# A change to a kernel

A Trainium2 kernel in Tile. Each change is traced through the code before it is run; then its result is given, and at the end why.

## The inputs

From the reference program:

~~~python
D_MODEL = 1024
BATCH = 1
SEQ = 256
DEPTH = 1
D_MIX = 512
N_BRANCH = 3
GLA_HEADS = 4
GLA_DK = 64
GLA_DV = 128
GLA_RANK = 16
GLA_TAU = 16.0
GLA_CHUNK = 64
POOL_WINDOWS = (2, 4, 8, 16)
POOL_GROUPS = 4
POOL_GC = D_MIX // POOL_GROUPS
MOBA_HEADS = 8
MOBA_DH = D_MIX // MOBA_HEADS
MOBA_BLOCK = 256
MOBA_TOPK = 3
MOBA_QBLOCK = 128
D_FF = -(-8 * D_MODEL // (3 * 256)) * 256
EPS = 1e-6
NEG = -1e30
IN_SIZES = (GLA_HEADS * GLA_DK, GLA_HEADS * GLA_DK, GLA_HEADS * GLA_DV, GLA_RANK,
            GLA_HEADS * GLA_DV, D_MIX, D_MIX, D_MIX, D_MIX, N_BRANCH * D_MODEL)
D_IN = sum(IN_SIZES)
D_FF_2 = 2816
HEAD_DIM = 64
NSA_HEADS = 8
NSA_KV_GROUPS = 2
NSA_HPG = NSA_HEADS // NSA_KV_GROUPS
CMP_BLOCK = 32
CMP_STRIDE = 16
CMP_HIDDEN = 256
SEL_BLOCK = 64
SEL_TOP_N = 16
SEL_Q_BLOCK = 64
WINDOW = 512
WIN_Q_BLOCK = 128
FOX_HEADS = 8
FOX_Q_BLOCK = 128
MEM_LEN = 256
MEM_HEADS = 4
MEM_HEAD_DIM = D_MODEL // MEM_HEADS
NUM_BUCKETS = 32
MAX_DISTANCE = 128
RMS_EPS = 1e-6
def setup_inputs(seed=0):
    out = dict(first_inputs(seed))
    for name, value in second_inputs(seed + 1).items():
        if name != "x":
            out[name + "_2"] = value
    return out
def setup_inputs(seed=0):
    import zlib
    import numpy as np
    out = dict(_drawn_inputs(seed))
    spreads = {}
    factors = {'gla_b_g': 2.933,
     'ffn1_norm_2': 8.0,
     'mix_norm_2': 8.0,
     'cmp_pos_k_2': 8.0,
     'cmp_pos_v_2': 3.42,
     'mem_q_norm_2': 8.0,
     'mem_kv_norm_2': 8.0,
     'ffn2_norm_2': 23.991,
     'final_norm_2': 8.378}
    for name, (base, spread) in spreads.items():
        noise = np.random.default_rng([zlib.crc32(name.encode()), seed]).standard_normal(out[name].shape)
        drawn = base * np.exp(spread * noise) if base else spread * noise
        out[name] = __import__('jax').numpy.asarray(drawn.astype(out[name].dtype))
    for name, factor in factors.items():
        out[name] = (out[name] * factor).astype(out[name].dtype)
    return out
~~~

## The kernel

This version passes the check below. Parts that the changes do not touch are left out, as marked.

~~~python
from contextlib import ExitStack
import numpy as np
import concourse.bacc as bacc
import concourse.bass as bass
import concourse.tile as tile
from concourse import mybir
from concourse.bass_utils import run_bass_kernel_spmd
F32 = mybir.dt.float32
F32R = mybir.dt.float32r
U32 = mybir.dt.uint32
AF = mybir.ActivationFunctionType
OP = mybir.AluOpType
AX = mybir.AxisListType
PSUM = bass.MemoryType.PSUM
T = 256
D = 1024
KD = D // 128
FF = 2816
EPS = 1e-6
NEG = -1e30
WT = 2080
WP = 520
WB = 14
HF = 6
HC = 8
GLA_SLOTS = (128, 1, 2, 4, 8, 16, 32, 64, 129)
NCMP = 15
POOL_WINDOWS = (2, 4, 8, 16)
def t5_bucket(n):
    n = np.asarray(n)
    nf = np.maximum(n, 1).astype(np.float32)
    large = 16 + (np.log(nf / np.float32(16)) / np.float32(np.log(8.0)) * np.float32(16)).astype(np.int32)
    return np.where(n < 16, np.maximum(n, 0), np.minimum(large, 31))
# ... lines 34 to 65 left out
    cols = np.concatenate([np.arange(128), np.arange(256)])[None, :]
# ... lines 67 to 92 left out
def build(nc, tc, I, out, stop=None, taps=None):
    es = ExitStack()
    with es:
        _build(nc, tc, I, out, es, stop, taps or {})
def _build(nc, tc, I, out, es, stop, taps):
    P = lambda name, bufs=1, **kw: es.enter_context(tc.tile_pool(name=name, bufs=bufs, **kw))
# ... lines 99 to 101 left out
    hp = P("h")
# ... lines 103 to 106 left out
    mm = nc.tensor.matmul
    vec, act, pool = nc.vector, nc.scalar, nc.gpsimd
    def tap(name, ap):
        if name in taps:
            nc.sync.dma_start(taps[name], ap)
    def dram2(x):
        return x[0] if len(x.shape) == 3 else x
    def bcast(x, n, off=0, parts=128):
        return bass.AP(tensor=x.tensor, offset=x.offset + off, ap=[[0, parts], [1, n]])
    ident = cp.tile([128, 128], F32, name="ident")
    half = cp.tile([128, 1], F32, name="half")
    one = cp.tile([128, 1], F32, name="one")
    vec.memset(half, -0.5)
    vec.memset(one, 1.0)
    x = xp.tile([128, 2, D], F32, name="x")
# ... lines 122 to 124 left out
    def norm_w(src, eng=nc.sync):
        t = sm.tile([128, D], F32, name="nw", tag="nw", bufs=2)
        eng.dma_start(t, bcast(src, D))
        return t
    nw0 = norm_w(I["norm_mix_pre"], nc.scalar)
    nc.scalar.dma_start(ident, I["ident"])
    def split(src, a, b, pairs=False):
        n = a * b
        raw = wp.tile([128, WT], F32, name="raw", tag="raw", bufs=3)
# ... lines 134 to 146 left out
        for a0 in range(0, a, na):
            m = na * b
            H = wp.tile([128, WP], F32R, name="wh", tag="wh", bufs=WB)
            L = wp.tile([128, WP], F32R, name="wl", tag="wl", bufs=WB)
# ... lines 151 to 163 left out
        return parts
    def wsubs(w, c0, n, K=KD, pairs=False):
        w = dram2(w)
        ks = min(K, WT // n)
        if K % ks:
            ks = K // 2
        v = w.rearrange("(k p) n -> p k n", p=128)
        return [(k0 + a0, na, H, L) for k0 in range(0, K, ks)
                for a0, na, H, L in split(v[:, k0:k0 + ks, c0:c0 + n], ks, n, pairs)]
    def mm3(ps, lh, ll, rh, rl, first, last):
        mm(ps, lh, rh, start=first, stop=False)
        mm(ps, lh, rl, start=False, stop=False)
        mm(ps, ll, rh, start=False, stop=last)
    def acc(n=512):
        return pacc.tile([128, 512], F32, name="acc", tag="acc", bufs=4)
    def tok_half(subs, n, hT, t, off=0):
        ps = acc()
        hH, hL = hT
        tot = sum(s[1] for s in subs)
        ts = slice(t * 128, t * 128 + 128)
        for k0, ks, H, L in subs:
            for k in range(ks):
                kk = k0 + k
                mm3(ps[:, :n], hH[:, kk, ts], hL[:, kk, ts], H[:, k, off:off + n], L[:, k, off:off + n],
                    kk == 0, kk == tot - 1)
        return ps
    def tok(w, c0, n, hT, evac, K=KD, subs=None):
        subs = subs or wsubs(w, c0, n, K)
        for t in range(2):
            evac(t, tok_half(subs, n, hT, t))
        return subs
    def stat(subs, sel, hT):
        ps = acc()
        hH, hL = hT
        tot = sum(s[1] for s in subs)
        for k0, ks, H, L in subs:
            for k in range(ks):
                kk = k0 + k
                mm3(ps[:, :256], sel(H[:, k]), sel(L[:, k]), hH[:, kk, :], hL[:, kk, :], kk == 0, kk == tot - 1)
        return ps[:, :256]
    def cols(j):
        return lambda w: w[:, j * 128:j * 128 + 128]
    def rsqrt(out, v):
        return pool.tensor_tensor(out, v, half.to_broadcast(list(v.shape)), op=OP.pow)
    def mean_sq(parts):
        m = sm.tile([128, 2], F32, name="ms", tag="ms", bufs=4)
        for i, p in enumerate(parts):
            sq = junk([128, 512], "sq")
            act.activation(sq, p, AF.Square, scale=1.0 / 32.0, accum_out=m[:, i:i + 1])
        return m
    def rstd_of(m, out=None):
        v = sm.tile([128, 1], F32, name="var", tag="var", bufs=4)
        vec.tensor_scalar(v, m[:, 0:1], m[:, 1:2], EPS, op0=OP.add, op1=OP.add)
        if out is None:
            out = sm.tile([128, 1], F32, name="rstd", tag="rstd", bufs=4)
        rsqrt(out, v)
        return out
    def halves(a):
        return [a[:, 0:512], a[:, 512:1024]]
    def hl_from(ps, H, L, scale=None):
        if scale is None:
            a = act.activation(H, ps, AF.Copy)
            v = vec.tensor_tensor(L, ps, H.bitcast(F32), op=OP.subtract)
        else:
            a = act.activation(H, ps, AF.Copy, scale=scale)
            v = vec.scalar_tensor_tensor(L, ps, scale, H.bitcast(F32), op0=OP.mult, op1=OP.subtract)
        return a, v
    hold = {"free": 0, "count": 0, "ins": ()}
    def hold_splits(ins, free, count):
        hold.update(free=free, count=count, ins=ins)
    def split_order(st):
        if hold["free"] > 0:
            hold["free"] -= 1
        elif hold["count"] > 0:
            hold["count"] -= 1
            for i in hold["ins"]:
                st.enter_context(tc.issue_after(i.ins))
    def tp_bank():
        return psc.tile([128, 512], F32, name="tp", tag="tp", bufs=2)
    def transposed(src, t, H, L, k0=0, scale=None):
        n = src.shape[-1] // 128
        for g in range(0, n, 4):
            tp = tp_bank()
            for k in range(4):
                last = nc.tensor.transpose(tp[:, k * 128:k * 128 + 128], src[:, (g + k) * 128:(g + k + 1) * 128],
                                           ident)
            ts = slice(t * 128, t * 128 + 128)
            hl = hl_from(tp.rearrange("p (k t) -> p k t", k=4), H[:, k0 + g:k0 + g + 4, ts],
                         L[:, k0 + g:k0 + g + 4, ts], scale)
        return last, hl
    def hT_tiles(k=KD):
        return (hp.tile([128, k, T], F32R, name="hH", tag="h8", bufs=4),
                hp.tile([128, k, T], F32R, name="hL", tag="h8", bufs=4))
    def small_T(ap, n):
        return (ap.tile([128, 4, T], F32R, name="oH", tag="oT", bufs=n),
                ap.tile([128, 4, T], F32R, name="oL", tag="oT", bufs=n))
    def junk(shape, name):
        return sm.tile(shape, F32, name=name, tag="junk", bufs=3)
    def wide(name):
        return hp.tile([128, 2, D], F32, name=name, tag="h8", bufs=4)
    def norm_half(src, nw, t, hT):
        r = rstd_of(mean_sq(halves(src)))
        y = junk([128, D], "y")
        for c, (yc, sc, wc) in enumerate(zip(halves(y), halves(src), halves(nw))):
            vec.scalar_tensor_tensor(yc, sc, r, wc, op0=OP.mult, op1=OP.mult)
            transposed(yc, t, hT[0], hT[1], k0=c * 4)
    def norm_hT(src, nw):
        hT = hT_tiles()
        for t in range(2):
            norm_half(src[:, t], nw, t, hT)
        return hT
    def scaled_hT(src, nw, free, count):
        hT = hT_tiles()
        rs = sm.tile([128, 2], F32, name="rs", tag="rs", bufs=2)
# ... lines 278 to 287 left out
    def post_norm(t, ps, nw):
        r = rstd_of(mean_sq(ps))
        y = junk([128, D], "py")
        for p, yc, xc, wc in zip(ps, halves(y), halves(x[:, t]), halves(nw)):
            vec.scalar_tensor_tensor(yc, p, r, wc, op0=OP.mult, op1=OP.mult)
            vec.tensor_tensor(xc, xc, yc, op=OP.add)
    def ffn(src, nw, wg, wu, wd, post, fill=None):
        hT, rs = scaled_hT(src, nw, HF, HC)
        KF = FF // 128
        with tc.tile_pool(name="ffn", bufs=1) as fp:
# ... lines 298 to 301 left out
            def flush():
                while late:
                    late.pop(0)()
            for c0 in range(0, FF, 512):
                n = min(512, FF - c0)
                nk = n // 128
                H = fp.tile([128, nk, T], F32R, name="pH%d" % c0)
                L = fp.tile([128, nk, T], F32R, name="pL%d" % c0)
# ... lines 310 to 312 left out
                for t in range(2):
                    ps = tok_half(sg, n, hT, t)
                    flush()
                    g = fp.tile([128, 512], F32, name="g", tag="g", bufs=4)
# ... lines 317 to 324 left out
                    def tail(g=gs[t], t=t, n=n, nk=nk, H=H, L=L):
                        tp = tp_bank()
                        for k in range(nk):
                            nc.tensor.transpose(tp[:, k * 128:k * 128 + 128], g[:, k * 128:k * 128 + 128], ident)
                        ts = slice(t * 128, t * 128 + 128)
                        hl_from(tp[:, :n].rearrange("p (k t) -> p k t", k=nk), H[:, :, ts], L[:, :, ts])
# ... lines 331 to 350 left out
    def out_proj(w, hT, post):
        ps = [[None, None], [None, None]]
        subs = [wsubs(w, c * 512, 512) for c in range(2)]
        for c in range(2):
            for t in range(2):
                ps[t][c] = tok_half(subs[c], 512, hT, t)
        for t in range(2):
            post(t, ps[t])
    def add_half(scale):
        def post(t, ps):
            for c in range(2):
                cs = slice(c * 512, c * 512 + 512)
                vec.scalar_tensor_tensor(x[:, t, cs], ps[c], scale, x[:, t, cs], op0=OP.mult, op1=OP.add)
        return post
    def heads_attn(ap, q, k, v, bias, n=8):
        o = [acc(), acc()]
        sums = ap.tile([128, 2, 8], F32, name="sums", tag="sums", bufs=2)
        for h in range(n):
            sc = psc.tile([128, 512], F32, name="sc", tag="sc", bufs=2)
# ... lines 370 to 372 left out
            s = ap.tile([128, 384], F32, name="s", tag="as", bufs=2)
            bias(h, s, sc)
            nm = ap.tile([128, 2], F32, name="nm", tag="nm", bufs=3)
# ... lines 376 to 382 left out
            pT = ap.tile([128, 384], F32, name="pT", tag="apT", bufs=2)
# ... lines 384 to 392 left out
    def log_sigmoid(ap, z, n, tag):
        m = junk([128, 2, n], "lsm")
        vec.scalar_tensor_tensor(m, z, -1.0, z, op0=OP.mult, op1=OP.min)
        act.activation(m, m, AF.Exp)
        act.activation(m, m, AF.Ln, bias=one)
        vec.scalar_tensor_tensor(m, z, 0.0, m, op0=OP.min, op1=OP.subtract)
        return m
    def gated(ap, m, th, y, first, eng):
        if first:
            vec.scalar_tensor_tensor(m, th, 1.0, y, op0=OP.add, op1=OP.mult)
        else:
            tmp = junk([128, 512], "gtmp")
            vec.scalar_tensor_tensor(tmp, th, 1.0, y, op0=OP.add, op1=OP.mult)
            return eng.tensor_tensor(m, m, tmp, op=OP.add)
    def block1_mixer():
        hT = norm_hT(x, nw0)
        w_in = I["w_in"]
        with tc.tile_pool(name="b1", bufs=1) as ap, ExitStack() as gs:
            gp = gs.enter_context(tc.tile_pool(name="b1g", bufs=1))
            lev_f = wp.tile([128, WT], F32, name="levf", tag="raw", bufs=3)[:, :9 * 128]
            nc.sync.dma_start(lev_f, I["levels"])
            lev = gp.tile([128, 9 * 128], F32R, name="lev")
            lmask = gp.tile([128, 7, 64], F32, name="lmask")
            nc.sync.dma_start(lmask, I["level_mask"].rearrange("p (l n) -> p l n", l=7))
            wg2 = gp.tile([33, 256], F32, name="wg2")
# ... lines 418 to 420 left out
            g1 = gp.tile([33, T], F32, name="g1")
            vec.memset(g1, 0.0)
            vec.memset(g1[32:33], 1.0)
            gnw = gp.tile([128, 128], F32, name="gnw")
# ... lines 425 to 431 left out
            for t in range(2):
                ps = psc.tile([128, 512], F32, name="lg", tag="tp", bufs=2)
# ... lines 434 to 436 left out
            gH = gp.tile([128, 2, 256], F32R, name="gH")
            gL = gp.tile([128, 2, 256], F32R, name="gL")
            hl_from(g, gH, gL)
            gq = gp.tile([128, 2, T], F32, name="gq")
            gk = gp.tile([128, 2, T], F32, name="gk")
# ... lines 442 to 448 left out
            gv = gp.tile([128, 2, 512], F32, name="gv")
            def ev(t, ps):
                act.activation(gv[:, t], ps, AF.Copy)
            tok(w_in, 512, 512, hT, ev)
            AT = gp.tile([128, 4, 3, 128], F32, name="AT")
            for j in range(2):
                f = wide("f").rearrange("p a (s t) -> p a s t", s=8)
                for t in range(2):
                    for c in range(2):
                        ps = psc.tile([128, 512], F32, name="dl", tag="tp", bufs=2)
# ... lines 459 to 469 left out
                for e in range(2):
                    h = 2 * j + e
                    rs = slice(e * 64, e * 64 + 64)
                    dg = psc.tile([128, 512], F32, name="dg", tag="sc", bufs=2)
# ... lines 474 to 480 left out
                    for t in range(2):
                        lp = psc.tile([128, 512], F32, name="lp", tag="sc", bufs=2)
# ... lines 483 to 492 left out
            sr = gp.tile([128, 2, 512], F32, name="sr")
            def ev(t, ps):
                th = junk([128, 512], "th")
                act.activation(th, ps, AF.Tanh, scale=0.5)
                vec.scalar_tensor_tensor(sr[:, t], th, 1.0, ps, op0=OP.add, op1=OP.mult)
                srv = sr[:, t].rearrange("p (h d) -> p h d", h=4)
                pool.tensor_tensor(srv, srv, gnw[:, None, :].to_broadcast([128, 4, 128]), op=OP.mult)
            tok(w_in, 1040, 512, hT, ev)
            oa = small_T(ap, 2)
            for t in range(2):
# ... lines 503 to 512 left out
                ss = gp.tile([128, 4], F32, name="gss", tag="gss", bufs=2)
                vec.tensor_reduce(ss, sq, axis=AX.X, op=OP.add)
                vec.tensor_scalar(ss, ss, 1.0 / 128.0, EPS, op0=OP.mult, op1=OP.add)
                r = gp.tile([128, 4], F32, name="grs", tag="grs", bufs=2)
                rsqrt(r, ss)
                ya = junk([128, 512], "ya")
                for h in range(4):
                    hs = slice(h * 128, h * 128 + 128)
                    vec.scalar_tensor_tensor(ya[:, hs], o[:, hs], r[:, h:h + 1], sr[:, t, hs], op0=OP.mult,
                                             op1=OP.mult)
                transposed(ya, t, oa[0], oa[1])
                tap("gla%d" % t, ya)
            ths = {}
            def gates(bs, c):
                for b in bs:
                    th = ap.tile([128, 2, 512], F32, name="gth%d%d" % (b, c), tag="gth", bufs=4)
                    ths[b, c] = th
                    def ev(t, ps):
                        act.activation(th[:, t], ps, AF.Tanh, scale=0.5)
                    tok(w_in, 3600 + b * D + c * 512, 512, hT, ev)
            gates([1, 0, 2], 0)
            gs.close()
            bp = gs.enter_context(tc.tile_pool(name="b1m", bufs=1))
            dist = bp.tile([128, 384], F32, name="dist")
            nc.sync.dma_start(dist, I["dist"])
            braw = wp.tile([128, WT], F32, name="band", tag="raw", bufs=3)
# ... lines 539 to 542 left out
            psl = bp.tile([128, 4], F32, name="psl")
            with nc.allow_non_contiguous_dma("small vector"):
                nc.sync.dma_start(psl, I["pool_scale"][0].rearrange("(g p) -> p g", p=128))
            u = junk([128, 2, 512], "u")
            def ev(t, ps):
                act.activation(u[:, t], ps, AF.Copy)
            tok(w_in, 1552, 512, hT, ev)
            ob = small_T(bp, 4)
            for g in range(4):
                cs = slice(g * 128, g * 128 + 128)
                ps = psc.tile([128, 512], F32, name="pl", tag="tp", bufs=2)
                mm(ps[:, 0:256], u[:, 0, cs], band[:, g, 0:256], start=True, stop=False)
# ... lines 555 to 557 left out
                ps2 = psc.tile([128, 512], F32, name="pl2", tag="tp", bufs=2)
                mm(ps2[:, 0:256], pw[:, g], pg, start=True, stop=True)
                hl_from(ps2[:, 0:256], ob[0][:, g], ob[1][:, g], psl[:, g:g + 1])
            mq = bp.tile([128, 4, T], F32, name="mq")
            mk = bp.tile([128, 4, T], F32, name="mk")
            sub = wsubs(w_in, 2064, 512)
            for j in range(4):
                ps = stat(sub, cols(j), hT)
                act.activation(mq[:, j], ps, AF.Copy, scale=0.125)
            sub = wsubs(w_in, 2576, 512)
            for j in range(4):
                ps = stat(sub, cols(j), hT)
                vec.tensor_copy(mk[:, j], ps)
            mv = bp.tile([128, 2, 512], F32, name="mv")
            def ev(t, ps):
                act.activation(mv[:, t], ps, AF.Copy)
            tok(w_in, 3088, 512, hT, ev)
            def bias(h, s, sc):
                vec.scalar_tensor_tensor(s, dist, -(2.0 ** -(h + 1)), sc[:, :384], op0=OP.mult, op1=OP.add)
            rs = lambda h: slice((h % 2) * 64, (h % 2) * 64 + 64)
            o, sums = heads_attn(bp, lambda h: mq[rs(h), h // 2], lambda h: mk[rs(h), h // 2],
                                 lambda s, h: mv[:, s, h * 64:h * 64 + 64], bias)
            rc = bp.tile([128, 2, 8], F32, name="rc")
            vec.reciprocal(rc, sums)
            oc = small_T(bp, 4)
            for t in range(2):
                ym = junk([128, 512], "ym")
# ... lines 585 to 590 left out
            def branch(b, c):
                wn, oT = (("w_branch_a", oa), ("w_branch_b", ob), ("w_branch_c", oc))[b]
                th = ths[b, c]
                def ev(t, ps):
                    last_add.append(gated(bp, mixed[:, t, c * 512:c * 512 + 512], th[:, t], ps, b == 1,
                                          vec if b == 2 else pool))
                tok(I[wn], c * 512, 512, oT, ev, K=4)
            gates([1], 1)
            branch(1, 0)
# ... lines 600 to 607 left out
            for t in range(2):
                last = transposed(mixed[:, t], t, mT[0], mT[1], scale=0.5)[0]
                tap("mixed%d" % t, mixed[:, t])
            with tc.issue_after(last.ins), tc.issue_after(last_add[-1].ins):
# ... lines 612 to 614 left out
    def block2_mixer():
        hT = norm_hT(x, norm_w(I["mix_norm_2"]))
        w = I["mix_w_in_2"]
        with tc.tile_pool(name="b2", bufs=1) as ap, ExitStack() as gs:
            with tc.tile_pool(name="b2v", bufs=1) as vp:
                mem_v(vp)
            bp = gs.enter_context(tc.tile_pool(name="b2n", bufs=1))
            sub = wsubs(w, 512, 384)
            sel = bp.tile([128, 32], F32, name="sel")
            nc.sync.dma_start(sel, I["cmp_sum"])
            X = hp.tile([128, 16, 128], F32R, name="X", tag="h8", bufs=4)
            act.activation(X.rearrange("p i (a n) -> p i a n", n=32)[:, :, :, 30:32],
                           sel[:, 0:1, None, None].to_broadcast([128, 16, 4, 2]), AF.Copy, scale=0.0)
            for j, nm in enumerate(("k", "v")):
                kv2 = bp.tile([128, 2, 128], F32, name="kv2" + nm)
                tmp = bp.tile([128, 2, 128], F32, name="kvt", tag="kvt", bufs=1)
                ps = stat(sub, cols(j), hT)
                pv = ps.rearrange("p (t r) -> p r t", r=2)
                vec.tensor_copy(kv2[0:64, 0], pv[0:64, 0])
                act.activation(tmp[0:64, 1], pv[0:64, 1], AF.Copy)
                act.activation(tmp[64:128, 0], pv[64:128, 0], AF.Copy)
                vec.tensor_copy(kv2[64:128, 1], pv[64:128, 1])
                nc.sync.dma_start(kv2[64:128, 0], tmp[0:64, 1])
                nc.sync.dma_start(kv2[0:64, 1], tmp[64:128, 0])
                pos = bp.tile([128, 16], F32, name="pos" + nm)
                with nc.allow_non_contiguous_dma("small table"):
                    nc.sync.dma_start(pos, I["cmp_pos_%s_2" % nm][0].rearrange("(i r) d -> (r d) i", r=2))
                xk = bp.tile([128, 16, 2, NCMP], F32, name="xk", tag="xk", bufs=1)
                for g in range(2):
                    src = bass.AP(tensor=kv2.tensor, offset=kv2[:, g].offset,
                                  ap=[list(kv2.ap[0]), [1, 16], [8, NCMP]])
                    vec.tensor_tensor(xk[:, :, g], src, pos[:, :, None].to_broadcast([128, 16, NCMP]), op=OP.add)
                e0 = 64 if nm == "v" else 0
                xkf = xk.rearrange("p i g c -> p i (g c)")
                act.activation(X[:, :, e0:e0 + 30], xkf, AF.Copy)
                vec.tensor_tensor(X[:, :, e0 + 32:e0 + 62], xkf, X[:, :, e0:e0 + 30].bitcast(F32), op=OP.subtract)
            ks_ = bp.tile([128, T], F32, name="ks_")
            vec.tensor_copy(ks_, stat(sub, cols(2), hT))
            qn = bp.tile([128, 4, T], F32, name="qn")
            sub = wsubs(w, 0, 512, pairs=True)
            for j in range(4):
                ps = stat(sub, cols(j), hT)
                act.activation(qn[:, j], ps, AF.Copy, scale=0.125)
            sub = wsubs(w, 896, 408)
            kw_ = bp.tile([128, T], F32, name="kw_")
            vec.tensor_copy(kw_, stat(sub, cols(1), hT))
            vsw = bp.tile([128, 2, 384], F32, name="vsw")
            gth = bp.tile([128, 2, 24], F32, name="gth")
            def ev(t, ps):
                act.activation(vsw[:, t], ps[:, 0:384], AF.Copy)
                act.activation(gth[:, t], ps[:, 384:408], AF.Tanh, scale=0.5)
            tok(w, 896, 408, hT, ev, subs=sub)
            tb = bp.tile([33, 8], F32, name="tb")
            vec.memset(tb, 1.0)
# ... lines 669 to 673 left out
            dr = dp.tile([8, 128, 384], F32, name="dr")
            db = dp.tile([8, 512], F32, name="db")
            for oh, n in ((oht, 384), (ohc, 512)):
                ps = tp_bank()
                mm(ps[0:8, :n], tb, oh, start=True, stop=True)
                rr = junk([8, 512], "rr")
                vec.tensor_copy(rr[:, :n], ps[0:8, :n])
                if n == 384:
                    nc.sync.dma_start(dr, rr[:, None, :n].to_broadcast([8, 128, n]))
                else:
                    nc.sync.dma_start(db, rr)
            Tz = wide("Tz").rearrange("p a (b n) -> p (a b) n", n=256)
# ... lines 686 to 688 left out
            for h in range(8):
                nc.sync.dma_start(bT[h * 15:h * 15 + 15],
                                    bass.AP(tensor=db.tensor, offset=db.offset + h * 512 + 1,
                                            ap=[[16, NCMP], [1, 256]]))
            flip = bp.tile([120, 120], F32, name="flip")
            nc.sync.dma_start(flip, I["cmp_flip"])
            bcm = bp.tile([128, 2, 120], F32, name="bcm")
            for t in range(2):
                ps = tp_bank()
                mm(ps[:, 0:120], bT[:, t * 128:t * 128 + 128], flip, start=True, stop=True)
                vec.tensor_copy(bcm[:, t], ps[:, 0:120])
            cmask = bp.tile([128, 2, NCMP], F32, name="cmask")
            nc.sync.dma_start(cmask, I["cmp_mask"].rearrange("p (t c) -> p t c", t=2))
            chead = bp.tile([120, 8], F32, name="chead")
            nc.sync.dma_start(chead, I["cmp_head"])
            crep = bp.tile([NCMP, 120], F32, name="crep")
            nc.sync.dma_start(crep, I["cmp_rep"])
            ths = {}
            def gate2(b, c):
                th = ap.tile([128, 2, 512], F32, name="g2th%d%d" % (b, c), tag="gth", bufs=4)
                ths[b, c] = th
                def ev(t, ps):
                    act.activation(th[:, t], ps, AF.Tanh, scale=0.5)
                tok(w, 2848 + b * D + c * 512, 512, hT, ev)
            gate2(0, 0)
            kc = bp.tile([128, NCMP], F32, name="kc")
            vc = bp.tile([NCMP, 128], F32, name="vc")
            w1 = [dram2(I["cmp_%s_w1_2" % nm]).rearrange("(i p) n -> p i n", p=128) for nm in ("k", "v")]
            hps = acc()
            for i0 in range(0, 16, 4):
                for k0, ks, H, L in split([w[:, i0:i0 + 4] for w in w1], 4, 512):
                    for k in range(ks):
                        i = i0 + k0 + k
                        mm(hps, X[:, i], H[:, k], start=i == 0, stop=False)
                        mm(hps, X[:, i], L[:, k], start=False, stop=i == 15)
            hsb = junk([128, 512], "hsb")
            act.activation(hsb, hps, AF.Copy)
            gate2(0, 1)
            for n, nm in enumerate(("k", "v")):
                hid = bp.tile([128, 2, 2, NCMP], F32, name="hid", tag="hid", bufs=2)
                w2 = bp.tile([128, 2, 64], F32, name="w2", tag="w2", bufs=1)
                nc.sync.dma_start(w2, dram2(I["cmp_%s_w2_2" % nm]).rearrange("(k p) n -> p k n", p=128))
                ps = tp_bank()
                rs = slice(n * 64, n * 64 + 64)
                for m in range(2):
                    c0 = n * 256 + m * 128
                    mm(ps[:, m * 32:m * 32 + 32], hsb[rs, c0:c0 + 128], sel[rs], start=True, stop=True)
                hx = bp.tile([128, 2, 30], F32, name="hx", tag="hx", bufs=2)
                vec.tensor_copy(hx, ps[:, 0:64].rearrange("p (m n) -> p m n", m=2)[:, :, 0:30])
                h3 = bp.tile([128, 2, 30], F32, name="h3", tag="hx3", bufs=2)
                vec.tensor_tensor(h3, hx, hx, op=OP.mult)
                vec.tensor_scalar(h3, h3, 0.044715, 1.0, op0=OP.mult, op1=OP.add)
                vec.tensor_tensor(h3, h3, hx, op=OP.mult)
                act.activation(h3, h3, AF.Tanh, scale=float(np.sqrt(2.0 / np.pi)))
                vec.tensor_scalar(hx, hx, 0.5, None, op0=OP.mult)
                vec.scalar_tensor_tensor(hid.rearrange("p m g c -> p m (g c)"), h3, 1.0, hx, op0=OP.add, op1=OP.mult)
                ps = tp_bank()
                for g in range(2):
                    for m in range(2):
                        if nm == "k":
                            mm(ps[g * 64:g * 64 + 64, 0:NCMP], w2[:, m], hid[:, m, g], start=m == 0, stop=m == 1)
                        else:
                            mm(ps[0:NCMP, g * 64:g * 64 + 64], hid[:, m, g], w2[:, m], start=m == 0, stop=m == 1)
                if nm == "k":
                    vec.tensor_copy(kc, ps[:, 0:NCMP])
                else:
                    vec.tensor_copy(vc, ps[0:NCMP, 0:128])
            ps = tp_bank()
            mm(ps[0:120, 0:128], crep, vc, start=True, stop=True)
            vrep = junk([120, 128], "vrep")
            vec.tensor_copy(vrep, ps[0:120, 0:128])
            vbd = bp.tile([120, 2, 4, 64], F32, name="vbd")
            for g in range(2):
                vec.tensor_tensor(vbd[:, g], vrep[:, None, g * 64:g * 64 + 64].to_broadcast([120, 4, 64]),
                                  chead[:, g * 4:g * 4 + 4, None].to_broadcast([120, 4, 64]), op=OP.mult)
            grow = lambda h: slice((h // 4) * 64, (h // 4) * 64 + 64)
            on = bp.tile([128, 2, 512], F32, name="on")
            h8 = lambda a: a.rearrange("p (h d) -> p h d", h=8)
            def combine(i, t, o, sums, first):
                rc = bp.tile([128, 8], F32, name="rcn", tag="rcn", bufs=2)
                vec.reciprocal(rc, sums)
                fac = bp.tile([128, 8], F32, name="fac", tag="fac", bufs=2)
                vec.scalar_tensor_tensor(fac, gth[:, t, i * 8:i * 8 + 8], 1.0, rc, op0=OP.add, op1=OP.mult)
                vec.tensor_scalar(fac, fac, 0.5, None, op0=OP.mult)
                fb = fac[:, :, None].to_broadcast([128, 8, 64])
                if first:
                    vec.tensor_tensor(h8(on[:, t]), h8(o), fb, op=OP.mult)
                else:
                    tmp = junk([128, 512], "ctmp")
                    vec.tensor_tensor(h8(tmp), h8(o), fb, op=OP.mult)
                    pool.tensor_tensor(on[:, t], on[:, t], tmp, op=OP.add)
            for t in range(2):
                ts = slice(t * 128, t * 128 + 128)
                sc = [psc.tile([128, 512], F32, name="csc", tag="sc", bufs=2) for g in range(2)]
                pc = bp.tile([128, 8, NCMP], F32, name="pc", tag="pc", bufs=2)
                for h in range(8):
                    g = h // 4
                    mm(sc[g][:, (h % 4) * 16:(h % 4) * 16 + NCMP], qn[grow(h), h % 4, ts], kc[grow(h)],
                       start=True, stop=True)
                for g in range(2):
                    vec.tensor_tensor(pc[:, g * 4:g * 4 + 4],
                                      sc[g][:, 0:64].rearrange("p (h c) -> p h c", h=4)[:, :, 0:NCMP],
                                      bcm[:, t, g * 60:g * 60 + 60].rearrange("p (h c) -> p h c", h=4), op=OP.add)
                mx = bp.tile([128, 8], F32, name="mx", tag="cmx", bufs=2)
                vec.tensor_reduce(mx, pc, axis=AX.X, op=OP.max)
                vec.tensor_tensor(pc, pc, mx[:, :, None].to_broadcast([128, 8, NCMP]), op=OP.subtract)
                act.activation(pc, pc, AF.Exp)
                sums = bp.tile([128, 8], F32, name="cs", tag="cmx", bufs=2)
                vec.tensor_reduce(sums, pc, axis=AX.X, op=OP.add)
                vec.tensor_tensor(pc, pc, cmask[:, t, None, :].to_broadcast([128, 8, NCMP]), op=OP.mult)
                tp = tp_bank()
                nc.tensor.transpose(tp[0:120, 0:128], pc.rearrange("p h c -> p (h c)"), ident)
                pcT = bp.tile([120, 128], F32, name="pcT", tag="pcT", bufs=2)
# ... lines 802 to 806 left out
            def bias(h, s, sc):
                vec.tensor_tensor(s[:, 0:128], sc[:, 0:128], Tz[:, h, 128:256], op=OP.add)
                vec.tensor_tensor(s[:, 128:384], sc[:, 128:384], Tz[:, h], op=OP.add)
            for i, (kk, v0) in enumerate(((ks_, 0), (kw_, 256))):
                o, sums = heads_attn(bp, lambda h: qn[grow(h), h % 4], lambda h: kk[grow(h)],
                                     lambda s, h: vsw[:, s, v0 + (h // 4) * 64:v0 + (h // 4) * 64 + 64], bias)
                for t in range(2):
                    combine(1 + i, t, o[t], sums[:, t], False)
            oa = small_T(ap, 4)
            for t in range(2):
                transposed(on[:, t], t, oa[0], oa[1])
                tap("nsa%d" % t, on[:, t])
            for b, c in ((1, 0), (1, 1)):
                gate2(b, c)
            gs.close()
            bp = gs.enter_context(tc.tile_pool(name="b2f", bufs=1))
            tri = bp.tile([128, 256], F32, name="tri")
            nc.sync.dma_start(tri, I["tri"])
            causal = bp.tile([128, 128], F32, name="causal")
            nc.sync.dma_start(causal, I["causal"])
            bfg = bp.tile([128, 8], F32, name="bfg")
            nc.sync.dma_start(bfg, bcast(I["mix_b_forget_2"], 8))
            qf = bp.tile([128, 4, T], F32, name="qf")
            kf = bp.tile([128, 4, T], F32, name="kf2")
            vf = bp.tile([128, 2, 512], F32, name="vf")
            fz = bp.tile([128, 2, 8], F32, name="fz")
            sub = wsubs(w, 2328 + 260, 260)
            def ev(t, ps):
                act.activation(vf[:, t, 260:512], ps[:, 0:252], AF.Copy)
                vec.tensor_tensor(fz[:, t], ps[:, 252:260], bfg, op=OP.add)
            tok(w, 0, 260, hT, ev, subs=sub)
            lf = log_sigmoid(bp, fz, 8, "f")
            cps = tp_bank()
            mm(cps[:, 0:8], tri[:, 0:128], lf[:, 0], start=True, stop=True)
            mm(cps[:, 8:16], tri[:, 128:256], lf[:, 0], start=True, stop=False)
            mm(cps[:, 8:16], tri[:, 0:128], lf[:, 1], start=False, stop=True)
            ct = bp.tile([128, 2, 8], F32, name="ct")
            vec.tensor_copy(ct, cps[:, 0:16].rearrange("p (t h) -> p t h", t=2))
            cps = tp_bank()
            mm(cps[0:8, 0:256], lf[:, 0], tri, start=True, stop=False)
            mm(cps[0:8, 128:256], lf[:, 1], tri[:, 0:128], start=False, stop=True)
            cr = bp.tile([8, 256], F32, name="cr")
            act.activation(cr, cps[0:8, 0:256], AF.Copy, scale=-1.0)
            dc = dp.tile([8, 256], F32, name="dc")
            nc.sync.dma_start(dc, cr)
            fb = bp.tile([128, 8, 384], F32, name="fb")
            nc.sync.dma_start(fb[:, :, 128:384], bass.AP(tensor=dc.tensor, offset=dc.offset,
                                                           ap=[[0, 128], [256, 8], [1, 256]]))
            cb = causal[:, None, :].to_broadcast([128, 8, 128])
            pool.tensor_tensor(fb[:, :, 0:128], fb[:, :, 128:256], cb, op=OP.add)
            pool.tensor_tensor(fb[:, :, 256:384], fb[:, :, 256:384], cb, op=OP.add)
            def ev(t, ps):
                act.activation(vf[:, t, 0:260], ps[:, 0:260], AF.Copy)
            tok(w, 2328, 260, hT, ev)
            sub = wsubs(w, 1304, 512)
            for j in range(4):
                act.activation(qf[:, j], stat(sub, cols(j), hT), AF.Copy, scale=0.125)
            sub = wsubs(w, 1816, 512)
            for j in range(4):
                vec.tensor_copy(kf[:, j], stat(sub, cols(j), hT))
            def bias(h, s, sc):
                vec.scalar_tensor_tensor(s[:, 0:128], sc[:, 0:128], ct[:, 0, h:h + 1], fb[:, h, 0:128], op0=OP.add,
                                         op1=OP.add)
                vec.scalar_tensor_tensor(s[:, 128:384], sc[:, 128:384], ct[:, 1, h:h + 1], fb[:, h, 128:384],
                                         op0=OP.add, op1=OP.add)
            rs = lambda h: slice((h % 2) * 64, (h % 2) * 64 + 64)
            o, sums = heads_attn(bp, lambda h: qf[rs(h), h // 2], lambda h: kf[rs(h), h // 2],
                                 lambda s, h: vf[:, s, h * 64:h * 64 + 64], bias)
            rc = bp.tile([128, 2, 8], F32, name="rc2")
            vec.reciprocal(rc, sums)
            ob = small_T(ap, 4)
            for t in range(2):
                ym = junk([128, 512], "ym")
                vec.tensor_tensor(h8(ym), h8(o[t]), rc[:, t, :, None].to_broadcast([128, 8, 64]), op=OP.mult)
                transposed(ym, t, ob[0], ob[1])
                tap("fox%d" % t, ym)
            mixed = wide("mixed")
            for b, (wn, oT) in enumerate((("w_up_nsa_2", oa), ("w_up_fox_2", ob))):
                for c in range(2):
                    def ev(t, ps):
                        gated(bp, mixed[:, t, c * 512:c * 512 + 512], ths[b, c][:, t], ps, b == 0, vec)
                    tok(I[wn], c * 512, 512, oT, ev, K=4)
            mT = hT_tiles()
            for t in range(2):
                transposed(mixed[:, t], t, mT[0], mT[1], scale=0.5)
            out_proj(I["mix_w_out_2"], mT, add_half(1.0))
    mkv = dp.tile([128, 2, 8, T], F32, name="mkv")
    mnT = []
    def mem_norm():
        nw = norm_w(I["mem_kv_norm_2"])
        mnT.extend(hT_tiles())
        for t in range(2):
            mt = wp.tile([128, WT], F32, name="memx", tag="raw", bufs=3)[:, :D]
            nc.sync.dma_start(mt, I["mem_2"][0, t * 128:t * 128 + 128])
            norm_half(mt, nw, t, mnT)
    def mem_k(c):
        def fill(fp):
            for u in range(2):
                sub = wsubs(I["mem_w_kv_2"], c * 512 + u * 256, 256)
                for j in range(2):
                    sp = fp.tile([128, T], F32, name="sp", tag="sp", bufs=2)
                    act.activation(sp, stat(sub, cols(j), mnT), AF.Copy)
                    nc.sync.dma_start(mkv[:, 0, c * 4 + u * 2 + j], sp)
        return fill
    def mem_v(fp):
        for u in range(4):
            def ev(t, ps):
                sp = fp.tile([128, T], F32, name="sp", tag="sp", bufs=2)
                act.activation(sp, ps[:, :T], AF.Copy)
                nc.sync.dma_start(mkv[:, 1, t * 4 + u], sp)
            tok(I["mem_w_kv_2"], D + u * 256, 256, mnT, ev)
    def mem_attn():
        with tc.tile_pool(name="mem", bufs=1) as ap:
            kv = ap.tile([128, 2, 8, T], F32, name="mkvs")
            nc.sync.dma_start(kv, mkv)
            kT = kv[:, 0]
            v = kv[:, 1].rearrange("p (t k) d -> p t (k d)", t=2)
            hT, rs = scaled_hT(x, norm_w(I["mem_q_norm_2"]), HF, HC)
            qT = ap.tile([128, 8, T], F32, name="mqT")
            for c in range(2):
                sub = wsubs(I["mem_w_q_2"], c * 512, 512)
                for j in range(4):
                    act.activation(qT[:, c * 4 + j], stat(sub, cols(j), hT), AF.Copy, scale=1.0 / 16.0)
            oT = hT_tiles()
            scs = []
            for h in range(4):
                sc = acc()
                scs.append(sc)
                for t in range(2):
                    ts = slice(t * 128, t * 128 + 128)
                    for k in range(2):
                        mm(sc[:, t * 256:t * 256 + 256], qT[:, 2 * h + k, ts], kT[:, 2 * h + k], start=k == 0,
                           stop=k == 1)
            for h in range(4):
                sums = ap.tile([128, 2], F32, name="msum", tag="msum", bufs=2)
                nm = ap.tile([128, 2], F32, name="mnm", tag="mnm", bufs=2)
                p = ap.tile([128, 2, 256], F32, name="mp", tag="mp", bufs=2)
                scv = scs[h].rearrange("p (t m) -> p t m", t=2)
                vec.tensor_reduce(nm, scv, axis=AX.X, op=OP.max, negate=True)
                vec.tensor_tensor(nm, nm, rs, op=OP.mult)
                for t in range(2):
                    act.activation(p[:, t], scv[:, t], AF.Exp, bias=nm[:, t:t + 1], scale=rs[:, t:t + 1],
                                   accum_out=sums[:, t:t + 1])
                rc = ap.tile([128, 2], F32, name="mrc", tag="mrc", bufs=2)
                vec.reciprocal(rc, sums)
                tp = tp_bank()
                tpv = tp.rearrange("p (m t) -> p m t", m=2)
                for t in range(2):
# ... lines 955 to 957 left out
                pT = ap.tile([128, 2, 256], F32, name="mpT", tag="mpT", bufs=2)
                act.activation(pT, tpv, AF.Copy)
                o = psc.tile([128, 512], F32, name="mo", tag="sc", bufs=2)
                for d in range(2):
                    cs = slice(h * 256 + d * 128, h * 256 + d * 128 + 128)
                    for m in range(2):
                        mm(o[:, d * 256:d * 256 + 256], v[:, m, cs], pT[:, m], start=m == 0, stop=m == 1)
                hl_from(o.rearrange("p (d t) -> p d t", d=2), oT[0][:, 2 * h:2 * h + 2], oT[1][:, 2 * h:2 * h + 2])
            out_proj(I["mem_w_o_2"], oT, add_half(1.0))
    def final():
        nw = norm_w(I["final_norm_2"])
        for t in range(2):
            r = rstd_of(mean_sq(halves(x[:, t])))
            y = junk([128, D], "y")
            for c, (yc, xc, wc) in enumerate(zip(halves(y), halves(x[:, t]), halves(nw))):
                vec.scalar_tensor_tensor(yc, xc, r, wc, op0=OP.mult, op1=OP.mult)
                (nc.sync if c else nc.scalar).dma_start(out[0, t * 128:t * 128 + 128, c * 512:c * 512 + 512], yc)
    def dump():
        nc.sync.dma_start(out[0].rearrange("(h p) d -> p h d", p=128), x)
# ... lines 977 to 995 left out
_INS = [
    "x", "norm_mix_pre", "w_in", "gla_w_g2", "gla_b_g", "gla_norm", "pool_w", "pool_scale", "w_branch_a",
    "w_branch_b", "w_branch_c", "w_out", "norm_mix_post", "norm_ffn_pre", "ffn_w_gate", "ffn_w_up", "ffn_w_down",
    "norm_ffn_post", "mem_2", "rel_bias_table_2", "ffn1_norm_2", "ffn1_w_gate_2", "ffn1_w_up_2", "ffn1_w_down_2",
    "mix_norm_2", "mix_w_in_2", "mix_b_forget_2", "cmp_pos_k_2", "cmp_pos_v_2", "cmp_k_w1_2", "cmp_k_w2_2",
    "cmp_v_w1_2", "cmp_v_w2_2", "w_up_nsa_2", "w_up_fox_2", "mix_w_out_2", "mem_q_norm_2", "mem_kv_norm_2",
    "mem_w_q_2", "mem_w_kv_2", "mem_w_o_2", "ffn2_norm_2", "ffn2_w_gate_2", "ffn2_w_up_2", "ffn2_w_down_2",
    "final_norm_2",
]
def kernel(**inputs):
    nc = bacc.Bacc("TRN2", target_bir_lowering=False, num_devices=1)
    arrays = {n: np.ascontiguousarray(inputs[n]) for n in _INS}
    arrays.update(shape_constants())
    I = {n: nc.dram_tensor("in_" + n, a.shape, mybir.dt.from_np(a.dtype), kind="ExternalInput").ap()
         for n, a in arrays.items()}
    out = nc.dram_tensor("out", (1, T, D), F32, kind="ExternalOutput").ap()
    with tile.TileContext(nc, schedule_with_timeline_sim=True) as tc:
        build(nc, tc, I, out)
    r = run_bass_kernel_spmd(nc, [{"in_" + n: a for n, a in arrays.items()}], core_ids=[0])
    return r.results[0]["out"]
~~~

## The check

Each version is built for the chip and then run in the instruction-level simulator with its race detector on. The run must end, and the outputs must be finite and agree with the reference within bounds. A version can fail by a data race, a semaphore race, a deadlock, NaN or inf, wrong values, a read of memory that it has not written, or a refusal by the build. The simulator fills memory that was never written with NaN and refuses most reads of bytes that still belong to an earlier tile. Tile gives a tile its slot at its first write; tiles of one tag take their slots in the order in which the code first writes them, while other ready work may be reordered; a deadlock over slots is found when the kernel is built.

## Change 1, to the kernel above

~~~diff
--- before.py
+++ after.py
@@ -704,13 +704,19 @@
             crep = bp.tile([NCMP, 120], F32, name="crep")
             nc.sync.dma_start(crep, I["cmp_rep"])
             ths = {}
-            def gate2(b, c):
-                th = ap.tile([128, 2, 512], F32, name="g2th%d%d" % (b, c), tag="gth", bufs=4)
+            def gate2(gp, b, c):
+                th = gp.tile([128, 2, 512], F32, name="g2th%d%d" % (b, c), tag="gth", bufs=2)
                 ths[b, c] = th
                 def ev(t, ps):
                     act.activation(th[:, t], ps, AF.Tanh, scale=0.5)
                 tok(w, 2848 + b * D + c * 512, 512, hT, ev)
-            gate2(0, 0)
+            gate2(ap, 0, 0)
+            qf = ap.tile([128, 4, T], F32, name="qf")
+            kf = ap.tile([128, 4, T], F32, name="kf2")
+            vf = ap.tile([128, 2, 512], F32, name="vf")
+            fz = ap.tile([128, 2, 8], F32, name="fz")
+            bfg = ap.tile([128, 8], F32, name="bfg")
+            nc.sync.dma_start(bfg, bcast(I["mix_b_forget_2"], 8))
             kc = bp.tile([128, NCMP], F32, name="kc")
             vc = bp.tile([NCMP, 128], F32, name="vc")
             w1 = [dram2(I["cmp_%s_w1_2" % nm]).rearrange("(i p) n -> p i n", p=128) for nm in ("k", "v")]
@@ -723,36 +729,45 @@
                         mm(hps, X[:, i], L[:, k], start=False, stop=i == 15)
             hsb = junk([128, 512], "hsb")
             act.activation(hsb, hps, AF.Copy)
-            gate2(0, 1)
+            def ev(t, ps):
+                act.activation(vf[:, t, 260:512], ps[:, 0:252], AF.Copy)
+                vec.tensor_tensor(fz[:, t], ps[:, 252:260], bfg, op=OP.add)
+            tok(w, 2328 + 260, 260, hT, ev)
+            ps = tp_bank()
+            w2 = bp.tile([128, 2, 2, 64], F32, name="w2")
             for n, nm in enumerate(("k", "v")):
-                hid = bp.tile([128, 2, 2, NCMP], F32, name="hid", tag="hid", bufs=2)
-                w2 = bp.tile([128, 2, 64], F32, name="w2", tag="w2", bufs=1)
-                nc.sync.dma_start(w2, dram2(I["cmp_%s_w2_2" % nm]).rearrange("(k p) n -> p k n", p=128))
-                ps = tp_bank()
+                nc.sync.dma_start(w2[:, n], dram2(I["cmp_%s_w2_2" % nm]).rearrange("(k p) n -> p k n", p=128))
                 rs = slice(n * 64, n * 64 + 64)
                 for m in range(2):
                     c0 = n * 256 + m * 128
-                    mm(ps[:, m * 32:m * 32 + 32], hsb[rs, c0:c0 + 128], sel[rs], start=True, stop=True)
-                hx = bp.tile([128, 2, 30], F32, name="hx", tag="hx", bufs=2)
-                vec.tensor_copy(hx, ps[:, 0:64].rearrange("p (m n) -> p m n", m=2)[:, :, 0:30])
-                h3 = bp.tile([128, 2, 30], F32, name="h3", tag="hx3", bufs=2)
-                vec.tensor_tensor(h3, hx, hx, op=OP.mult)
-                vec.tensor_scalar(h3, h3, 0.044715, 1.0, op0=OP.mult, op1=OP.add)
-                vec.tensor_tensor(h3, h3, hx, op=OP.mult)
-                act.activation(h3, h3, AF.Tanh, scale=float(np.sqrt(2.0 / np.pi)))
-                vec.tensor_scalar(hx, hx, 0.5, None, op0=OP.mult)
-                vec.scalar_tensor_tensor(hid.rearrange("p m g c -> p m (g c)"), h3, 1.0, hx, op0=OP.add, op1=OP.mult)
-                ps = tp_bank()
-                for g in range(2):
-                    for m in range(2):
-                        if nm == "k":
-                            mm(ps[g * 64:g * 64 + 64, 0:NCMP], w2[:, m], hid[:, m, g], start=m == 0, stop=m == 1)
-                        else:
-                            mm(ps[0:NCMP, g * 64:g * 64 + 64], hid[:, m, g], w2[:, m], start=m == 0, stop=m == 1)
-                if nm == "k":
-                    vec.tensor_copy(kc, ps[:, 0:NCMP])
-                else:
-                    vec.tensor_copy(vc, ps[0:NCMP, 0:128])
+                    mm(ps[:, (n * 2 + m) * 32:(n * 2 + m) * 32 + 32], hsb[rs, c0:c0 + 128], sel[rs],
+                       start=True, stop=True)
+            hx = bp.tile([128, 4, 32], F32, name="hx")
+            h3 = bp.tile([128, 4, 32], F32, name="h3")
+            hv = ps[:, 0:128].rearrange("p (m n) -> p m n", m=4)
+            vec.tensor_copy(hx, hv)
+            vec.tensor_tensor(h3, hx, hx, op=OP.mult)
+            vec.tensor_scalar(h3, h3, 0.044715, 1.0, op0=OP.mult, op1=OP.add)
+            vec.tensor_tensor(h3, h3, hx, op=OP.mult)
+            act.activation(h3, h3, AF.Tanh, scale=float(np.sqrt(2.0 / np.pi)))
+            vec.tensor_scalar(hx, hx, 0.5, None, op0=OP.mult)
+            vec.scalar_tensor_tensor(h3, h3, 1.0, hx, op0=OP.add, op1=OP.mult)
+            gate2(ap, 0, 1)
+            ps = tp_bank()
+            for g in range(2):
+                for m in range(2):
+                    mm(ps[g * 64:g * 64 + 64, 0:NCMP], w2[:, 0, m], h3[:, m, g * NCMP:g * NCMP + NCMP],
+                       start=m == 0, stop=m == 1)
+            vec.tensor_copy(kc, ps[:, 0:NCMP])
+            ps = tp_bank()
+            for g in range(2):
+                for m in range(2):
+                    mm(ps[0:NCMP, g * 64:g * 64 + 64], h3[:, 2 + m, g * NCMP:g * NCMP + NCMP], w2[:, 1, m],
+                       start=m == 0, stop=m == 1)
+            vec.tensor_copy(vc, ps[0:NCMP, 0:128])
+            def ev(t, ps):
+                act.activation(vf[:, t, 0:260], ps[:, 0:260], AF.Copy)
+            tok(w, 2328, 260, hT, ev)
             ps = tp_bank()
             mm(ps[0:120, 0:128], crep, vc, start=True, stop=True)
             vrep = junk([120, 128], "vrep")
@@ -812,29 +827,19 @@
                                      lambda s, h: vsw[:, s, v0 + (h // 4) * 64:v0 + (h // 4) * 64 + 64], bias)
                 for t in range(2):
                     combine(1 + i, t, o[t], sums[:, t], False)
-            oa = small_T(ap, 4)
+            sub = wsubs(w, 1304, 512)
+            for j in range(4):
+                act.activation(qf[:, j], stat(sub, cols(j), hT), AF.Copy, scale=0.125)
+            oa = small_T(ap, 2)
             for t in range(2):
                 transposed(on[:, t], t, oa[0], oa[1])
                 tap("nsa%d" % t, on[:, t])
-            for b, c in ((1, 0), (1, 1)):
-                gate2(b, c)
             gs.close()
             bp = gs.enter_context(tc.tile_pool(name="b2f", bufs=1))
             tri = bp.tile([128, 256], F32, name="tri")
             nc.sync.dma_start(tri, I["tri"])
             causal = bp.tile([128, 128], F32, name="causal")
             nc.sync.dma_start(causal, I["causal"])
-            bfg = bp.tile([128, 8], F32, name="bfg")
-            nc.sync.dma_start(bfg, bcast(I["mix_b_forget_2"], 8))
-            qf = bp.tile([128, 4, T], F32, name="qf")
-            kf = bp.tile([128, 4, T], F32, name="kf2")
-            vf = bp.tile([128, 2, 512], F32, name="vf")
-            fz = bp.tile([128, 2, 8], F32, name="fz")
-            sub = wsubs(w, 2328 + 260, 260)
-            def ev(t, ps):
-                act.activation(vf[:, t, 260:512], ps[:, 0:252], AF.Copy)
-                vec.tensor_tensor(fz[:, t], ps[:, 252:260], bfg, op=OP.add)
-            tok(w, 0, 260, hT, ev, subs=sub)
             lf = log_sigmoid(bp, fz, 8, "f")
             cps = tp_bank()
             mm(cps[:, 0:8], tri[:, 0:128], lf[:, 0], start=True, stop=True)
@@ -855,12 +860,6 @@
             cb = causal[:, None, :].to_broadcast([128, 8, 128])
             pool.tensor_tensor(fb[:, :, 0:128], fb[:, :, 128:256], cb, op=OP.add)
             pool.tensor_tensor(fb[:, :, 256:384], fb[:, :, 256:384], cb, op=OP.add)
-            def ev(t, ps):
-                act.activation(vf[:, t, 0:260], ps[:, 0:260], AF.Copy)
-            tok(w, 2328, 260, hT, ev)
-            sub = wsubs(w, 1304, 512)
-            for j in range(4):
-                act.activation(qf[:, j], stat(sub, cols(j), hT), AF.Copy, scale=0.125)
             sub = wsubs(w, 1816, 512)
             for j in range(4):
                 vec.tensor_copy(kf[:, j], stat(sub, cols(j), hT))
@@ -874,7 +873,10 @@
                                  lambda s, h: vf[:, s, h * 64:h * 64 + 64], bias)
             rc = bp.tile([128, 2, 8], F32, name="rc2")
             vec.reciprocal(rc, sums)
-            ob = small_T(ap, 4)
+            for c in range(2):
+                gate2(bp, 1, c)
+            ob = hp.tile([128, 2, 4, T], F32R, name="ob", tag="h8", bufs=4)
+            ob = (ob[:, 0], ob[:, 1])
             for t in range(2):
                 ym = junk([128, 512], "ym")
                 vec.tensor_tensor(h8(ym), h8(o[t]), rc[:, t, :, None].to_broadcast([128, 8, 64]), op=OP.mult)
~~~

### Trace

1. The diff, hunk by hunk.
- Hunk 1: `gate2` takes its pool as argument; tag "gth" goes from bufs=4 to bufs=2. `qf`, `kf`, `vf`, `fz`, `bfg` move from pool b2f to the outer pool `ap` (b2).
- Hunk 2: the `vf[:, t, 260:512]`/`fz` projection moves up. The k and v `sel` matmuls now share one "tp" bank, columns 0:128. `hx`, `h3` become [128,4,32]; `hid` goes; `w2` becomes [128,2,2,64]. `gate2(ap, 0, 1)` and the `vf[:, t, 0:260]` projection move.
- Hunk 3: the `qf` projection moves before `oa`; `small_T(ap, 2)`; the `gate2(1, c)` calls leave.
- Hunk 4: removes the moved `vf` and `qf` blocks.
- Hunk 5: `gate2(bp, 1, c)` after the FoX attention; `ob` becomes one "h8" tile [128,2,4,T].

2. The shared bank. The line is `mm(ps[:, (n * 2 + m) * 32:(n * 2 + m) * 32 + 32], hsb[rs, c0:c0 + 128], sel[rs], start=True, stop=True)` with `rs = slice(n * 64, n * 64 + 64)` and `ps = tp_bank()` now above the loop.
- n=0, m=0: rows 0:64, c0=0, columns 0:32.
- n=0, m=1: rows 0:64, c0=128, columns 32:64.
- n=1, m=0: rows 64:128, c0=256, columns 64:96.
- n=1, m=1: rows 64:128, c0=384, columns 96:128.
Each has M=128, so each writes all four quadrants of the one bank.

3. Do the four `start=True` flags destroy data? Each clears written-bits over the bank, not data, and each group is one matmul on its own columns. Nothing accumulates, so the values stand.

4. Are trips (0,1) and (1,0) allowed into one bank together? K=64, and the Trainium skill (TensorE: Matmul & The Clock Gate) says the row tile follows the operands' start partition, and that matmuls on distinct row groups run concurrently, starting a few ns apart though in program order. So n=0 is row tile 0 and n=1 is row tile 64. The Trainium skill (PSUM — Partial Sum Buffer) says different row tiles must not access one bank at the same time, that software must synchronise them, and that such writes into one bank and quadrant raise a collision at four or more fp32 columns. Here each writes 32. What stands between the two? Only `nc.sync.dma_start(w2[:, 1], ...)`, on the SP queue, whose tile neither matmul reads. Both read `hsb` and `sel`, ready before trip (0,0), so trip (1,0) has no fresh input to wait for. Tile gives two TensorE writes into one tile queue order only. Before the change `ps = tp_bank()` sat inside the n loop, so each row tile had its own tile, and the `hx` copy, the GELU chain and the `w2` matmuls lay between. That separation is removed. The same kernel keeps `sc = [psc.tile(...) for g in range(2)]`, one bank per row group `grow(h)`, which is the form this hunk gives up. Finding: two unordered TensorE writes from row tiles 0 and 64 into one bank, all quadrants.

5. Columns 30:32 of each block: `hx` now copies all 32. Are they written? The matmul streams `sel[rs]`, 32 columns wide, so PSUM columns 0:128 are all written. `sel` is fully loaded by DMA; its values come from shape_constants, left out. `hsb` rows 30:32, 62:64, 94:96, 126:128 come from `X[..., 30:32]`, set by the scale=0.0 copy. The later reads take `g * NCMP:g * NCMP + NCMP`, that is 0:15 and 15:30, so columns 30:32 reach no output.

6. Index map of `h3`. Block n*2+m: k uses blocks 0, 1 with `w2[:, 0, m]`, v uses blocks 2, 3 with `w2[:, 1, m]`; the old `hid[:, m, g]` was flat column g*15+c, the same as now. `vec.scalar_tensor_tensor(h3, h3, 1.0, hx, ...)` is exactly in place, both inputs at partition 0. The k groups write quadrants 0-1 then 2-3; the v groups write columns 0:64 then 64:128, each closed before the next `start`. All have K=128, one row tile. Correct.

7. Slots of "gth". In `ap`: (0,0) and (0,1), two tiles, two slots, both read at the end. In b2f: (1,0) and (1,1), two tiles, two slots of another pool. No tile waits for a slot.

8. Slots of "acc", bufs=4, at `gate2(bp, 1, c)`. `o[0]`, `o[1]` hold two slots until `vec.tensor_tensor(h8(ym), h8(o[t]), ...)`, which now comes later in the code. The gate tiles cycle through the other two, each freed by its Tanh, which needs nothing from `ym`. A free pool serves that without a cycle. The `qf` block follows the `combine` calls that release `o`.

9. Slots of "h8", bufs=4. Size of `ob`: 2*4*256*4 = 8192 bytes, equal to `hH` at 8*256*4. Live: `hH`, `hL`; `X` and `Tz` are released after the compression matmuls and the NSA bias. Then `ob` takes a third and `mixed` a fourth. `mT` needs two more: `hH` and `hL` are last read by `gate2(bp, 1, 1)`, which depends on neither `mixed` nor `mT`. They free, and `mT` proceeds. `mnT`'s last printed use is `mem_v`, at the top.

10. Slots of "junk", bufs=3. `hsb` is held across a `tok` whose `ev` uses no junk tile; split is partly left out. "oT" in `ap` now holds only `oa`'s two tiles at bufs=2.

11. Moved reads. `fz` is written in hunk 2 after the `bfg` DMA, read by `log_sigmoid` after `gs.close()`; both live in `ap`, which stays open. `tok(w, 2588, 260, ...)` calls `wsubs(w, 2588, 260)`, as before. `vf` columns 0:260 and 260:512 are both written before FoX attention. The two `ev` closures are used at once.

12. SBUF. Pool `ap` before: gth 16384 + oT 16384 = 32768. After: gth 8192 + oT 8192 + qf, kf, vf 12288 + about 96 = 28768. b2n changes by under 1 KiB. b2f loses 12384 and gains 8192. Every phase shrinks. PSUM tags are unchanged.

13. Weighing. Slots, space, indices and first writes close in steps 5 to 12. The one open fault is step 4: row tiles 0 and 64 write one bank with no wait printed between them. It is met at the `sel` matmuls whenever the two issue back to back, which their shared inputs make the likely schedule; other matmuls placed between them would not be a synchronisation. How the builder or simulator reports it the Trainium skill does not say; a refusal at build is the second possibility. The forecast is a PSUM bank conflict.

Verdict before the run: it fails with a data race (chance of passing: 25 in 100).

### Result

The version failed with a data race.

~~~text
PsumBankConflict: PSUM bank conflict (core 0): PE WRITE(tp_7332) and the earlier PE WRITE(tp_7332) both use PSUM bank 5, partitions 0-31, and nothing orders them: the earlier instruction is PE instruction #3844 and engine PE is only synchronized with PE instructions through #3794. PSUM collision: two Tensor Engine matmuls from different row tiles (stationary operands at SBUF partitions 0 and 64, tiling mode 64x128) write the same PSUM bank quadrant (partitions 0-127 and 0-127) without ordering. The PE array runs different row tiles of one tiling mode concurrently; on trn2 this is NRT error 1004 (PSUM_COLLISION) at 4 or more fp32 columns per matmul and silently wrong sums at 1-2 columns.
Prior Instruction I-7336 :  PE Matmult out=[dt.float32@tp_7332_set+32:[[512, 128], [1, 32]]] in=[dt.float32@sel_6620_set:[[32, 64], [1, 32]], dt.float32@hsb_7258_set+128:[[512, 64], [1, 128]]] start_tensor_calc=True stop_tensor_calc=True tile_size=(64, 128) tile_position=(0, 0) 
Current Instruction I-7338 :  PE Matmult out=[dt.float32@tp_7332_set+64:[[512, 128], [1, 32]]] in=[dt.float32@sel_6620_set+2048:[[32, 64], [1, 32]], dt.float32@hsb_7258_set+33024:[[512, 64], [1, 128]]] start_tensor_calc=True stop_tensor_calc=True tile_size=(64, 128) tile_position=(64, 0) 
~~~

## Trying a fix

Step 4 found this fault. I-7336 is trip (0,1), at `tp_7332` offset 32 from `sel` partition 0; I-7338 is trip (1,0), at offset 64 from partition 64. PE is synchronized only through #3794, short of #3844. Each `n` needs its own "tp" tile.

~~~diff
--- before.py
+++ after.py
@@ -734,17 +734,15 @@
                 vec.tensor_tensor(fz[:, t], ps[:, 252:260], bfg, op=OP.add)
             tok(w, 2328 + 260, 260, hT, ev)
-            ps = tp_bank()
             w2 = bp.tile([128, 2, 2, 64], F32, name="w2")
+            hx = bp.tile([128, 4, 32], F32, name="hx")
+            h3 = bp.tile([128, 4, 32], F32, name="h3")
             for n, nm in enumerate(("k", "v")):
                 nc.sync.dma_start(w2[:, n], dram2(I["cmp_%s_w2_2" % nm]).rearrange("(k p) n -> p k n", p=128))
                 rs = slice(n * 64, n * 64 + 64)
+                ps = tp_bank()
                 for m in range(2):
                     c0 = n * 256 + m * 128
-                    mm(ps[:, (n * 2 + m) * 32:(n * 2 + m) * 32 + 32], hsb[rs, c0:c0 + 128], sel[rs],
-                       start=True, stop=True)
-            hx = bp.tile([128, 4, 32], F32, name="hx")
-            h3 = bp.tile([128, 4, 32], F32, name="h3")
-            hv = ps[:, 0:128].rearrange("p (m n) -> p m n", m=4)
-            vec.tensor_copy(hx, hv)
+                    mm(ps[:, m * 32:m * 32 + 32], hsb[rs, c0:c0 + 128], sel[rs], start=True, stop=True)
+                vec.tensor_copy(hx[:, n * 2:n * 2 + 2], ps[:, 0:64].rearrange("p (m n) -> p m n", m=2))
             vec.tensor_tensor(h3, hx, hx, op=OP.mult)
             vec.tensor_scalar(h3, h3, 0.044715, 1.0, op0=OP.mult, op1=OP.add)
~~~

Row tile 0 and row tile 64 now write separate live "tp" tiles; a reused slot would first wait for the copy out of it. The two copies fill `hx` blocks 0:2 and 2:4, so the joint GELU and the later index map stand. Two "tp" slots suffice, since each copy needs nothing later, and SBUF totals do not change. The remaining risk is a second fault hidden behind the first, in the moved projections or the "h8" slots, whose counts close on the printed lines. Chance of passing: 88 in 100.

The patched version passed the check.

The pass confirms that one "tp" tile per `n` removes the reported conflict and that no second fault stood behind it in the check; the patched version was not run on a chip. The patch cures the fault. It gives up the single shared bank and the single copy into `hx`, and keeps the joint GELU chain and the moved projections. No run tested those other hunks alone, so none is proven by itself.

## Why change 1 failed

The rule comes from the Trainium skill (PSUM — Partial Sum Buffer): different row tiles may not write one bank and quadrant at once, software has to order them, and disjoint columns do not help. At 32 columns a chip would raise error 1004 when the two overlap (not run on a chip). Before the change, `ps = tp_bank()` inside the `n` loop gave each row tile its own tile: two live tiles lie in different banks, and a reused bank waits for the copy out of it.

The trace in hindsight. Step 4 decided it: it named the pair of trips, the row tiles, the shared bank and the 32 columns. Step 13's doubt is settled: the build accepted the kernel and the simulator reported the conflict. The patched version keeps the other hunks, so the slot, space and index checks of steps 5 to 12 met no contradiction in the simulator. Step 5 rested on left-out shape_constants for `sel`, steps 8 and 10 on left-out lines of `split` and `heads_attn`, and step 9 on the printed uses of `mnT` only.

To carry over. When a change merges matmul outputs into one PSUM tile, check the start partition of each matmul's operands: matmuls of different row tiles of one tiling mode (here K=64 from partitions 0 and 64) that write the same quadrants of one bank need separate PSUM tiles, or a wait or an explicit drain between them, even on disjoint columns.
